# A change to a kernel

A Trainium2 kernel in raw Bass. Each change is traced through the code before it is run; then its result is given, and at the end why.

## The inputs

From the reference program:

~~~python
D_MODEL = 2048
BATCH = 1
SEQ = 256
DEPTH = 2
CHUNK = 64
N_A = DEPTH // 2
N_B = DEPTH - N_A
POOL_WINDOWS = (2, 4, 8, 16)
N_POOL_GROUPS = len(POOL_WINDOWS)
POOL_GC = D_MODEL // N_POOL_GROUPS
HEAD_DIM = 64
N_HEADS = D_MODEL // HEAD_DIM
KV_HEADS = N_HEADS // 8
GROUP = N_HEADS // KV_HEADS
WINDOW = 128
WIN_CHUNKS = WINDOW // CHUNK
ROT_DIM = HEAD_DIM // 4
ROPE_THETA = 500000.0
D_FF = ((8 * D_MODEL // 3 + 255) // 256) * 256
EPS = 1e-5
NEG = -1e30
kernel_name = "yoco_pool_swa_sink_hybrid"
_drawn_inputs = setup_inputs
def setup_inputs(seed: int = 0) -> dict:
    key = jax.random.key(seed)
    ks = jax.random.split(key, 16)
    f32 = jnp.float32
    D, F = D_MODEL, D_FF
    nrm = lambda k, shape, fan: jax.random.normal(k, shape, f32) * (fan ** -0.5)
    gain = lambda k, shape: 1.0 + 0.02 * jax.random.normal(k, shape, f32)
    return {
        "x": jax.random.normal(ks[0], (BATCH, SEQ, D), f32),
        "pool_norm": gain(ks[1], (N_A, D)),
        "pool_w": nrm(ks[2], (N_A, N_POOL_GROUPS, POOL_GC, POOL_GC), POOL_GC),
        "pool_b": 0.02 * jax.random.normal(ks[3], (N_A, N_POOL_GROUPS, POOL_GC), f32),
        "pool_scale": 0.5 + 0.1 * jax.random.normal(ks[4], (N_A, D), f32),
        "kv_norm": gain(ks[5], (D,)),
        "w_kv": nrm(ks[6], (D, 2 * KV_HEADS * HEAD_DIM), D),
        "attn_norm": gain(ks[7], (N_B, D)),
        "w_q": nrm(ks[8], (N_B, D, N_HEADS * HEAD_DIM), D),
        "sinks": jax.random.normal(ks[9], (N_B, N_HEADS), f32),
        "w_o": nrm(ks[10], (N_B, N_HEADS * HEAD_DIM, D), N_HEADS * HEAD_DIM),
        "ffn_norm": gain(ks[11], (DEPTH, D)),
        "w_gate": nrm(ks[12], (DEPTH, D, F), D),
        "w_up": nrm(ks[13], (DEPTH, D, F), D),
        "w_down": nrm(ks[14], (DEPTH, F, D), F),
        "final_norm": gain(ks[15], (D,)),
    }
def setup_inputs(seed=0):
    import zlib
    import numpy as np
    out = dict(_drawn_inputs(seed))
    spreads = {}
    factors = {'pool_norm': 5.41,
     'pool_b': 4.382,
     'kv_norm': 8.0,
     'attn_norm': 8.0,
     'sinks': 8.0,
     'ffn_norm': 2.925,
     'final_norm': 2.751}
    for name, (base, spread) in spreads.items():
        noise = np.random.default_rng([zlib.crc32(name.encode()), seed]).standard_normal(out[name].shape)
        drawn = base * np.exp(spread * noise) if base else spread * noise
        out[name] = __import__('jax').numpy.asarray(drawn.astype(out[name].dtype))
    for name, factor in factors.items():
        out[name] = (out[name] * factor).astype(out[name].dtype)
    return out
~~~

## The kernel

This version passes the check below. Parts that the changes do not touch are left out, as marked.

~~~python
from contextlib import ExitStack
import numpy as np
import concourse.bass as bass
from concourse import mybir
F32 = mybir.dt.float32
F32R = mybir.dt.float32r
ALU = mybir.AluOpType
ACT = mybir.ActivationFunctionType
AX_X = mybir.AxisListType.X
P = 128
D = 2048
S = 256
F = 5632
C = 512
T = S // P
KD = D // P
KF = F // P
NBLK = D // C
NFB = F // C
WINDOWS = (2, 4, 8, 16)
CHUNK = 64
NCH = S // CHUNK
DH = 64
GROUPS = 4
HPG = 8
PAIRS = HPG // 2
ROT = DH // 4
THETA = 500000.0
EPS = 1e-5
SCALE = DH ** -0.5
BANDW = P + max(WINDOWS)
RING = 4
LOADS_D = [(4 * i, 2, 2) for i in range(KD // 4)]
LOADS_F = [(4 * i, 2, 2) for i in range(8)] + [(32 + 3 * i, 2, 1) for i in range(4)]
def units_of(loads):
    out = []
    for k0, a, b in loads:
        out += [(k0, a, 0), (k0 + a, b, a * C)]
    return out
UNITS_D = units_of(LOADS_D)
UNITS_F = units_of(LOADS_F)
UD, UF = len(UNITS_D), len(UNITS_F)
LAP_POOL = 0
LAP_GU = [1, 44]
LAP_DOWN = [23, 66]
LAP_KV = 35
LAP_Q = 36
LAP_O = 40
JOB_GU = [4, 39]
JOB_DOWN = [26, 61]
JOB_KV = 30
JOB_Q = 31
JOB_O = 35
FILL_POOL, HI_POOL = 0, 0
FILL_DOWN, HI_DOWN = 4, 4
FILL_G = 5
FILL_Q = 3
FILL_O, HI_O = FILL_G + GROUPS * FILL_Q, 5
TURNED = 3
TURNED_O = 2
QUAD = 32
BLK_DOWN = [4, 12]
BLK_O = 8
WARM, KEEP = 21, 4
O_FIRST = [(0, i) for i in range(6)] + [(1, i) for i in range(6)] + [(0, 6), (0, 7), (1, 6), (1, 7)]
G_POOL, G_FFN0, G_FFN1, G_KV, G_ATTN = range(5)
def trunk(nc, x, pool_w, pool_rows, pool_scale, w_kv, w_q, w_o, w_gate, w_up, w_down, final_norm,
# ... lines 68 to 70 left out
    gate_v = [rows(w_gate[l]) for l in range(2)]
    up_v = [rows(w_up[l]) for l in range(2)]
# ... lines 73 to 77 left out
    with ExitStack() as ctx:
        top = [(nc.sbuf_base + 31) // 32 * 32]
        def at(name, shape, dt, offset):
            return nc.alloc_sbuf_tensor_at(name, shape, dt, offset=offset)
        def place(name, shape, dt):
            size = 4 * int(np.prod(shape[1:]))
            offset = top[0]
            top[0] += (size + 31) // 32 * 32
            return at(name, shape, dt, offset), offset
        h, _ = place("h", [P, T, D], F32)
        hT_hi, o_hi = place("hT_hi", [P, KF, S], F32R)
        hT_lo, o_lo = place("hT_lo", [P, KF, S], F32R)
        hT_f = at("hT_f", [P, KF, S], F32, o_lo)
        quad = at("quad", [P, T, C], F32, o_hi + 4 * (KF - 8) * S)
        xT_hi, o_xhi = place("xT_hi", [P, KD, S], F32R)
        xT_lo, o_xlo = place("xT_lo", [P, KD, S], F32R)
        xT_f = at("xT_f", [P, KD, S], F32, o_xlo)
        raw, _ = place("raw", [P, RING, 4 * C], F32)
        w_hi, _ = place("w_hi", [P, RING, 2 * C], F32R)
        w_lo, _ = place("w_lo", [P, RING, 2 * C], F32R)
# ... lines 98 to 145 left out
        acc = ctx.enter_context(nc.psum_tensor("acc", [P, 8, C], F32))
        TURN, WORK = 4, 6
        MIX = (WORK, TURN, WORK, WORK)
        def sem(name):
            return ctx.enter_context(nc.semaphore(name))
        raw_in = [sem(f"raw_in{i}") for i in range(RING)]
        hi_ready = sem("hi_ready")
        unit_ready = sem("unit_ready")
        unit_used = sem("unit_used")
        job_out = sem("job_out")
# ... lines 156 to 159 left out
        xt_hi = sem("xt_hi")
        xt_lo = sem("xt_lo")
        quad_full = sem("quad_full")
        at_full = sem("at_full")
        at_hi = sem("at_hi")
        at_lo = sem("at_lo")
        v_full = [sem(f"v_full{e}") for e in range(2)]
# ... lines 167 to 207 left out
        res_ready1 = sem("res_ready1")
        res_ready2 = sem("res_ready2")
        out_done = sem("out_done")
        def pair_bank(pair, t):
            return acc[:, bass.ds(2 * pair + t, 1), :].rearrange("p a n -> p (a n)")
        block = ctx.enter_context(nc.Block())
        @block.sync
        def _(sp):
            for t in range(T):
# ... lines 217 to 219 left out
                if t == 0:
                    sp.dma_start(band[:, 0:1, :], bands[:, 0:1, :]).then_inc(band0_in, 16)
            sp.dma_start(gains[:, :, :], gain_cols).then_inc(gains_in, 16)
            def load(lap, i, w, k0, tiles, col):
                ready = 8 * lap + 2 * i - 2 * RING + 2
                if not isinstance(ready, int) or ready > 0:
                    sp.wait_ge(unit_ready, ready)
                slot = i % RING
                sp.dma_start(raw[:, slot, 0:tiles * C].rearrange("p (k n) -> p k n", k=tiles),
                             w[:, k0:k0 + tiles, bass.ds(col, C)]).then_inc(raw_in[slot], 16)
            def load_gate_up(l, j):
                for m, w in enumerate((gate_v[l], up_v[l])):
                    for i, (k0, a, b) in enumerate(LOADS_D):
                        load(LAP_GU[l] + 2 * j, 4 * m + i, w, k0, a + b, j * C)
            def load_down(l, b):
                for i, (k0, a, c) in enumerate(LOADS_F):
                    load(LAP_DOWN[l] + 3 * b, i, down_v[l], k0, a + c, b * C)
# ... lines 237 to 241 left out
            for g in range(1, NBLK):
# ... lines 243 to 245 left out
                if g == 2:
                    sp.dma_start(sink[:, :], sink_rows).then_inc(small_in, 16)
                    sp.dma_start(ropes[:, :, :, :], rope).then_inc(small_in, 16)
            with sp.Fori(0, NFB) as j:
                load_gate_up(0, j)
            with sp.Fori(0, NBLK) as b:
                load_down(0, b)
            for i, (k0, a, c) in enumerate(LOADS_D):
# ... lines 254 to 260 left out
            with sp.Fori(2, NBLK) as b:
                for i, (k0, a, c) in enumerate(LOADS_D):
                    load(LAP_O + b, i, o_v, k0, a + c, b * C)
            with sp.Fori(0, NFB) as j:
                load_gate_up(1, j)
            with sp.Fori(0, NBLK) as b:
                load_down(1, b)
            for t in range(T):
# ... lines 269 to 273 left out
                sp.dma_start(out_v[:, t, 0:2 * C], res[:, t, 0:2 * C]).then_inc(out_done, 16)
            sp.wait_ge(out_done, 6 * 16)
        @block.scalar
        def _(ac):
            def round_hi(lap, i, tiles, off, gain=None, k0=0):
                if i % 2 == 0:
                    ac.wait_ge(raw_in[(i // 2) % RING], 16 * (lap + i // 8 + 1))
                used = 8 * lap + i - RING + 1
                if not isinstance(used, int) or used > 0:
                    ac.wait_ge(unit_used, used)
                slot = raw[:, (i // 2) % RING, off:off + tiles * C]
                if gain is None:
# ... lines 286 to 324 left out
            def act_hi(l, j):
                ac.wait_ge(at_full, NFB * l + j + 1)
                nc.scalar.activation(hT_hi[:, bass.ds(4 * j, 4), :], hT_f[:, bass.ds(4 * j, 4), :],
                                     ACT.Copy).then_inc(at_hi, 1)
# ... lines 329 to 336 left out
            def squares(job, c, blk):
                ac.wait_ge(job_out, job + 1)
                for t in range(T):
                    if not isinstance(blk, int) or blk + t > 0:
                        ac.wait_ge(sq_done, 2 * blk + t)
                    else:
                        ac.wait_ge(warm, 1)
                    nc.scalar.activation(sqdump[:, :], hblk[:, t, :], ACT.Square,
                                         accum_out=sumsq[:, t, bass.ds(c, 1)]).then_inc(sq_done, 1)
            def root(n, t=None):
                cols = slice(0, T) if t is None else slice(t, t + 1)
                ac.wait_ge(total_ready, n + 1)
                nc.scalar.activation(rms[:, cols], total[:, cols], ACT.Sqrt, bias=eps[:, :],
                                     scale=1.0 / D).then_inc(rms_ready, 1)
            def gate_out(l, j):
                job = JOB_GU[l] + 2 * j
                ac.wait_ge(unit_used, 8 * (LAP_GU[l] + 2 * j) + UD)
                if isinstance(j, int):
                    ac.wait_ge(r_ready, 3 + 2 * l)
                    ac.wait_ge(h_stored, [4, 12][l])
# ... lines 357 to 383 left out
                    mix_hi_part((i + 1) // 2 if i == 1 else (i - 1) // 2)
            turn_hi(FILL_POOL, xT_hi, 0, G_FFN0)
            squares(0, 0, 0)
            def gate_up(l, j, first):
                lap = LAP_GU[l] + 2 * j
                for i in range(2 * UD):
                    k0, tiles, off = UNITS_D[i % UD]
                    round_hi(lap, i, tiles, off)
                    if first and l == 0:
                        if i == 1 or i == 3:
                            c = i // 2 + 1
# ... lines 395 to 407 left out
                        act_hi(l, j - 1)
                    if i == 10:
                        gate_out(l, j)
            def down(l, b, first):
                lap = LAP_DOWN[l] + 3 * b
                for i, (k0, tiles, off) in enumerate(UNITS_F):
                    round_hi(lap, i, tiles, off)
# ... lines 415 to 420 left out
                    if not first and i == 5:
                        squares(JOB_DOWN[l] + b - 1, b - 1, BLK_DOWN[l] + b - 1)
            gate_up(0, 0, True)
            with ac.Fori(1, NFB) as j:
                gate_up(0, j, False)
            for b in range(NBLK):
                down(0, b, b == 0)
            def exps(item):
# ... lines 429 to 498 left out
            for g in range(GROUPS):
                for i, (k0, tiles, off) in enumerate(UNITS_D):
                    round_hi(LAP_Q + g, i, tiles, off, G_ATTN, k0)
                    if i == 2:
                        ac.wait_ge(unit_used, 8 * (LAP_Q + g))
                        if g == 0:
                            ac.wait_ge(r_ready, 4)
                            for half, t in ((0, 1), (1, 0)):
# ... lines 507 to 522 left out
            for n, (job, i) in enumerate(O_FIRST):
                k0, tiles, off = UNITS_D[i]
                round_hi(LAP_O, n, tiles, (n % 2) * 2 * C)
                if n == 2:
                    ac.wait_ge(unit_used, 8 * LAP_O)
                    ac.wait_ge(t_full[1], FILL_G + FILL_Q * 2 + 1)
                    q_out(JOB_Q + 3, q)
                if n < 6:
# ... lines 531 to 543 left out
                        turn_hi(FILL_O, xT_hi, 8, G_FFN1)
                        squares(JOB_O + 2, 2, BLK_O + 2)
            gate_up(1, 0, True)
            with ac.Fori(1, NFB) as j:
                gate_up(1, j, False)
            ac.wait_ge(sq_done, 2 * BLK_DOWN[1])
            nc.scalar.activation(sqdump[:, 0:1], eps[:, :], ACT.Sqrt).then_inc(warm, 1)
            ac.wait_ge(warm, 2)
# ... lines 552 to 560 left out
        @block.vector
        def _(ve):
            def split_lo(lap, i, tiles, off, gain=None, k0=0):
                ve.wait_ge(hi_ready, 8 * lap + i + 1)
                slot = raw[:, (i // 2) % RING, off:off + tiles * C]
                if gain is None:
                    nc.vector.tensor_tensor(w_lo[:, i % RING, 0:tiles * C], slot,
# ... lines 568 to 618 left out
            def h_turn(l, c, pbs):
                for pb in pbs:
                    src = hblk[pb * QUAD:(pb + 1) * QUAD, :, :].rearrange("r t (k q c) -> r t k q c", k=4, q=4)
                    for q in range(4):
                        dst = xT_f[q * QUAD:(q + 1) * QUAD, 4 * c:4 * c + 4, :].rearrange(
                            "c k (t b r) -> c t k b r", t=T, b=4)
                        last = nc.vector.transpose(dst[:, :, :, pb, :], src[:, :, :, q, :])
                    if pb == 3:
                        last.then_inc(xt_full, 1)
            def x_lo_part(l, c, gain=None):
                ve.wait_ge(xt_hi, TURNED * l + c + 1)
                if gain is None:
                    last = nc.vector.tensor_tensor(xT_lo[:, 4 * c:4 * c + 4, :], xT_f[:, 4 * c:4 * c + 4, :],
                                                   xT_hi[:, 4 * c:4 * c + 4, :].bitcast(F32), ALU.subtract)
                else:
                    for k in range(4 * c, 4 * c + 4):
                        last = lo_of(xT_lo, xT_hi, xT_f[:, k, :], gain, k)
                last.then_inc(xt_lo, 1)
            def residual_out(pair, c, used, blk, fill=None, turned=0):
                ve.wait_ge(unit_used, used)
                hblk_free(blk, fill, turned)
                for t in range(T):
                    last = nc.vector.tensor_tensor(hblk[:, t, :], pair_bank(pair, t), h[:, t, bass.ds(c * C, C)],
                                                   ALU.add)
                last.then_inc(job_out, 1)
# ... lines 644 to 646 left out
            def invert(n):
                ve.wait_ge(rms_ready, n + 1)
                nc.vector.reciprocal(r[:, :], rms[:, :]).then_inc(r_ready, 1)
            def up_out(l, j):
                job = JOB_GU[l] + 2 * j + 1
                pair = (JOB_GU[l] + 1) % 2
                ve.wait_ge(unit_used, 8 * (LAP_GU[l] + 2 * j) + 2 * UD)
                ve.wait_ge(job_out, job)
                for t in range(T):
                    last = nc.vector.scalar_tensor_tensor(out=act[:, t, :], in0=acc[:, 2 * pair + t, :],
# ... lines 657 to 703 left out
            def quad_turn(l, j, t):
                ve.wait_ge(job_out, JOB_GU[l] + 2 * j + 2)
                last = nc.vector.transpose(quad[:, t, :], act[:, t, :])
                if t == T - 1:
                    last.then_inc(quad_full, 1)
            def act_lo(l, j):
                ve.wait_ge(at_hi, NFB * l + j + 1)
                nc.vector.tensor_tensor(hT_lo[:, 4 * j:4 * j + 4, :], hT_f[:, 4 * j:4 * j + 4, :],
                                        hT_hi[:, 4 * j:4 * j + 4, :].bitcast(F32), ALU.subtract).then_inc(at_lo, 1)
            def gate_up(l, j, first):
                lap = LAP_GU[l] + 2 * j
                for i in range(2 * UD):
                    k0, tiles, off = UNITS_D[i % UD]
                    split_lo(lap, i, tiles, off)
# ... lines 718 to 725 left out
                            turn_lo(HI_POOL + 3, xT_lo, xT_hi, 12, G_FFN0)
                    if first and l == 1:
                        if i == 2:
                            residual_out((JOB_O + 3) % 2, 3, 8 * LAP_GU[1], BLK_O + 3, FILL_O)
                        if i == 5:
                            turn_lo(HI_O + 1, xT_lo, xT_hi, 12, G_FFN1)
                    if first and i == 6:
                        sum_up(3 if l == 0 else BLK_O + 3)
                    if first and i == 8:
                        invert(2 + 2 * l)
                        ve.wait_ge(r_ready, 3 + 2 * l)
                    if not first and i == 2:
                        up_out(l, j - 1)
                    if not first and i in (3, 4):
                        quad_turn(l, j - 1, i - 3)
                    if not first and i == 14:
                        act_lo(l, j - 1)
            def down(l, b, first):
                lap = LAP_DOWN[l] + 3 * b
                for i, (k0, tiles, off) in enumerate(UNITS_F):
# ... lines 746 to 751 left out
                        act_lo(l, NFB - 1)
                    if not first and i == 2:
                        pair = (JOB_DOWN[l] + b - 1) % 2
                        residual_out(pair, b - 1, 8 * lap, BLK_DOWN[l] + b - 1, None,
                                     b - 1 if l == 0 else 0)
                        if l == 0:
                            ve.wait_ge(job_out, JOB_DOWN[0] + b)
                    if not first and 3 <= i < 7 and l == 0:
                        h_turn(0, b - 1, [i - 3])
                    if not first and i == 9 and l == 0:
                        x_lo_part(0, b - 1)
            for j in range(NFB):
                gate_up(0, j, j == 0)
            for b in range(NBLK):
                down(0, b, b == 0)
            def row_stats(item):
# ... lines 768 to 831 left out
            for i, (k0, tiles, off) in enumerate(UNITS_D):
                split_lo(LAP_KV, i, tiles, off, G_KV, k0)
                if i == 2:
                    residual_out((JOB_DOWN[0] + 3) % 2, 3, 8 * LAP_KV, BLK_DOWN[0] + 3, None, TURNED)
                if i == 5:
                    turn_lo(HI_DOWN, xT_lo, xT_hi, 12)
                if i == 6:
# ... lines 839 to 870 left out
            for b in range(2, NBLK):
                for i, (k0, tiles, off) in enumerate(UNITS_D):
                    split_lo(LAP_O + b, i, tiles, off)
                    if b == 3 and i in (4, 7):
                        x_lo_part(1, i // 6, G_FFN1)
                    if b == 2 and i == 0:
                        residual_out(JOB_O % 2, 0, 8 * LAP_O + 14, BLK_O, FILL_DOWN)
                        ve.wait_ge(job_out, JOB_O + 1)
                    if b == 2 and i == 4:
                        residual_out((JOB_O + 1) % 2, 1, 8 * LAP_O + 16, BLK_O + 1, None, TURNED + 1)
                        ve.wait_ge(job_out, JOB_O + 2)
                    if i < 4:
                        h_turn(1, b - 2, [i])
                    if b == 3 and i == 5:
                        residual_out((JOB_O + 2) % 2, 2, 8 * (LAP_O + 3), BLK_O + 2, None, TURNED + TURNED_O)
            for j in range(NFB):
                gate_up(1, j, j == 0)
            down(1, 0, True)
            with ve.Fori(1, NBLK) as b:
                down(1, b, False)
# ... lines 891 to 919 left out
            first_cols, second_cols = slice(0, C // 2), slice(C // 2, C)
            done = finish(0, [(slice(0, C), pair_bank(last_pair, 0), (tile0_done, 1))], 0)
            finish(1, [(first_cols, pair_bank(last_pair, 1), (half0_done, 1)),
                       (second_cols, acc[:, TURN, 0:C // 2], (unit_used, 8 * LAP_DOWN[1] + NBLK * UF))], done)
        @block.tensor
        def _(te):
            def product(lap, i, at_hi, at_lo, k0, tiles, pair, first, last_unit, tokens=range(T), item=None):
                te.wait_ge(unit_ready, 8 * lap + i + 1)
                w = i % RING
                for kk in range(tiles):
                    k = k0 + kk
# ... lines 931 to 1004 left out
            pool_job(3)
            te.wait_ge(job_out, 3)
            turn(hblk, FILL_POOL + 2)
            def gate_up(l, j, first):
                lap = LAP_GU[l] + 2 * j
                for m in range(2):
                    job = JOB_GU[l] + 2 * j + m
                    pair_free(job)
# ... lines 1013 to 1024 left out
            def down(l, b, first):
                job = JOB_DOWN[l] + b
                pair_free(job)
                if first:
                    te.wait_ge(at_lo, NFB * l + NFB - 1)
                for u, (k0, tiles, _) in enumerate(UNITS_F):
                    if first and k0 + tiles > KF - 4:
                        te.wait_ge(at_lo, NFB * (l + 1))
                    product(LAP_DOWN[l] + 3 * b, u, hT_hi, hT_lo, k0, tiles, job % 2, u == 0, u == UF - 1)
            gate_up(0, 0, True)
            with te.Fori(1, NFB) as j:
                gate_up(0, j, False)
            down(0, 0, True)
            with te.Fori(1, NBLK) as b:
                down(0, b, False)
# ... lines 1040 to 1153 left out
                        te.wait_ge(job_out, JOB_O + 3)
                        turn(hblk, FILL_O)
            gate_up(1, 0, True)
            with te.Fori(1, NFB) as j:
                gate_up(1, j, False)
            down(1, 0, True)
            with te.Fori(1, NBLK - 1) as b:
                down(1, b, False)
# ... lines 1162 to 1260 left out
def kernel(x, pool_norm, pool_w, pool_b, pool_scale, kv_norm, w_kv, attn_norm, w_q, sinks, w_o,
# ... lines 1262 to 1278 left out
    args = {n[:-3]: nc.dram_tensor(n, a.shape, mybir.dt.from_np(a.dtype), kind="ExternalInput").ap()
# ... lines 1280 to 1282 left out
    out = nc.dram_tensor("out", (1, S, D), F32, kind="ExternalOutput").ap()
# ... lines 1284 to 1286 left out
~~~

## The check

Each version is built for the chip and then run in the instruction-level simulator with its race detector on. The run must end, and the outputs must be finite and agree with the reference within bounds. A version can fail by a data race, a semaphore race, a deadlock, NaN or inf, wrong values, a read of memory that it has not written, or a refusal by the build. The simulator fills memory that was never written with NaN and refuses most reads of bytes that still belong to an earlier tile.

## Change 1, to the kernel above

~~~diff
--- before.py
+++ after.py
@@ -1,4 +1,5 @@
 from contextlib import ExitStack
+from dataclasses import dataclass
 import numpy as np
 import concourse.bass as bass
 from concourse import mybir
@@ -40,12 +41,32 @@
 UNITS_D = units_of(LOADS_D)
 UNITS_F = units_of(LOADS_F)
 UD, UF = len(UNITS_D), len(UNITS_F)
-LAP_POOL = 0
-LAP_GU = [1, 44]
-LAP_DOWN = [23, 66]
-LAP_KV = 35
-LAP_Q = 36
-LAP_O = 40
+SUM_TURNS = NFB - 2
+SUM_UNITS = 19
+@dataclass
+class Lap:
+    n: object
+    layers: int
+    def __add__(self, k):
+        return Lap(self.n + k, self.layers)
+    def units(self, i=0):
+        return 8 * self.n + ((SUM_UNITS - 16) * SUM_TURNS * self.layers + i)
+    def loads(self, slot):
+        return self.n + (-1 if slot < 2 else 1) * SUM_TURNS * self.layers
+LAP_POOL = Lap(0, 0)
+LAP_GU = [Lap(1, 0), Lap(44, 1)]
+LAP_GU_END = [Lap(21, 1), Lap(64, 2)]
+LAP_DOWN = [Lap(23, 1), Lap(66, 2)]
+LAP_KV = Lap(35, 1)
+LAP_Q = Lap(36, 1)
+LAP_O = Lap(40, 1)
+SUM_ORDER = ["B11", ("gate", 2), ("gate", 3), "B21", ("gate", 4), "T1", ("gate", 5), ("gate", 6), ("gate", 7), "T2",
+             ("up", 2), "T3", "T4", ("up", 3), "B22", ("up", 4), ("up", 5), ("up", 6), ("up", 7)]
+AT = {u: n for n, u in enumerate(SUM_ORDER)}
+HALF = {"B11": (0, 0), "B21": (0, 2 * C), "T1": (1, 0), "T2": (1, 0), "T3": (0, 0), "T4": (0, 2 * C), "B22": (1, 2 * C)}
+LOADED = {("gate", 2): (2, 1), ("gate", 4): (3, 1), ("gate", 6): (2, 2),
+          ("up", 2): (3, 2), ("up", 4): (2, 3), ("up", 6): (3, 3)}
+P1, P5, P6, P7 = 4, 5, 6, 7
 JOB_GU = [4, 39]
 JOB_DOWN = [26, 61]
 JOB_KV = 30
@@ -89,6 +110,11 @@
         hT_lo, o_lo = place("hT_lo", [P, KF, S], F32R)
         hT_f = at("hT_f", [P, KF, S], F32, o_lo)
         quad = at("quad", [P, T, C], F32, o_hi + 4 * (KF - 8) * S)
+        xsum = at("xsum", [P, 4, S], F32, o_hi + 4 * (KF - 8) * S)
+        s_hi = at("s_hi", [P, 4, 2, P], F32R, o_hi + 4 * (KF - 4) * S)
+        common = at("common", [P, T, C], F32, o_lo + 4 * (KF - 8) * S)
+        s_lo = at("s_lo", [P, 4, 2, P], F32R, o_lo + 4 * (KF - 4) * S)
+        s_f = at("s_f", [P, 4, 2, P], F32, o_lo + 4 * (KF - 4) * S)
         xT_hi, o_xhi = place("xT_hi", [P, KD, S], F32R)
         xT_lo, o_xlo = place("xT_lo", [P, KD, S], F32R)
         xT_f = at("xT_f", [P, KD, S], F32, o_xlo)
@@ -160,6 +186,13 @@
         xt_hi = sem("xt_hi")
         xt_lo = sem("xt_lo")
         quad_full = sem("quad_full")
+        s_step = sem("s_step")
+        s_rounded = sem("s_rounded")
+        t_sum = sem("t_sum")
+        p1_copied = sem("p1_copied")
+        common_step = sem("common_step")
+        gate_sum = sem("gate_sum")
+        sums_free = sem("sums_free")
         at_full = sem("at_full")
         at_hi = sem("at_hi")
         at_lo = sem("at_lo")
@@ -208,6 +241,13 @@
         res_ready1 = sem("res_ready1")
         res_ready2 = sem("res_ready2")
         out_done = sem("out_done")
+        def turn_lap(l, j):
+            return LAP_GU[l] if j == 0 else LAP_GU_END[l]
+        def sum_units(l, j):
+            return SUM_UNITS * j + ((LAP_GU[l] + 2).units() - SUM_UNITS)
+        def sum_loads(l, j, slot, n):
+            each = 1 if slot < 2 else 3
+            return each * j + ((LAP_GU[l] + 2).loads(slot) - each + n)
         def pair_bank(pair, t):
             return acc[:, bass.ds(2 * pair + t, 1), :].rearrange("p a n -> p (a n)")
         block = ctx.enter_context(nc.Block())
@@ -221,7 +261,7 @@
                     sp.dma_start(band[:, 0:1, :], bands[:, 0:1, :]).then_inc(band0_in, 16)
             sp.dma_start(gains[:, :, :], gain_cols).then_inc(gains_in, 16)
             def load(lap, i, w, k0, tiles, col):
-                ready = 8 * lap + 2 * i - 2 * RING + 2
+                ready = lap.units(2 * i - 2 * RING + 2)
                 if not isinstance(ready, int) or ready > 0:
                     sp.wait_ge(unit_ready, ready)
                 slot = i % RING
@@ -230,7 +270,20 @@
             def load_gate_up(l, j):
                 for m, w in enumerate((gate_v[l], up_v[l])):
                     for i, (k0, a, b) in enumerate(LOADS_D):
-                        load(LAP_GU[l] + 2 * j, 4 * m + i, w, k0, a + b, j * C)
+                        load(turn_lap(l, j), 4 * m + i, w, k0, a + b, j * C)
+            def load_sum_turn(l, j):
+                before = sum_units(l, j)
+                for slot, w, i, ready in ((0, gate_v[l], 0, -SUM_UNITS + AT["T4"] + 1),
+                                          (1, up_v[l], 0, -SUM_UNITS + AT["B22"] + 1),
+                                          (2, gate_v[l], 1, -SUM_UNITS + AT["up", 5] + 1),
+                                          (3, gate_v[l], 2, 0),
+                                          (2, gate_v[l], 3, AT["gate", 3] + 1),
+                                          (3, up_v[l], 1, AT["gate", 5] + 1),
+                                          (2, up_v[l], 2, AT["gate", 7] + 1),
+                                          (3, up_v[l], 3, AT["up", 3] + 1)):
+                    sp.wait_ge(unit_ready, before + ready)
+                    sp.dma_start(raw[:, slot, :].rearrange("p (k n) -> p k n", k=4),
+                                 w[:, 4 * i:4 * i + 4, bass.ds(j * C, C)]).then_inc(raw_in[slot], 16)
             def load_down(l, b):
                 for i, (k0, a, c) in enumerate(LOADS_F):
                     load(LAP_DOWN[l] + 3 * b, i, down_v[l], k0, a + c, b * C)
@@ -246,8 +299,10 @@
                 if g == 2:
                     sp.dma_start(sink[:, :], sink_rows).then_inc(small_in, 16)
                     sp.dma_start(ropes[:, :, :, :], rope).then_inc(small_in, 16)
-            with sp.Fori(0, NFB) as j:
-                load_gate_up(0, j)
+            load_gate_up(0, 0)
+            with sp.Fori(1, NFB - 1) as j:
+                load_sum_turn(0, j)
+            load_gate_up(0, NFB - 1)
             with sp.Fori(0, NBLK) as b:
                 load_down(0, b)
             for i, (k0, a, c) in enumerate(LOADS_D):
@@ -261,8 +316,10 @@
             with sp.Fori(2, NBLK) as b:
                 for i, (k0, a, c) in enumerate(LOADS_D):
                     load(LAP_O + b, i, o_v, k0, a + c, b * C)
-            with sp.Fori(0, NFB) as j:
-                load_gate_up(1, j)
+            load_gate_up(1, 0)
+            with sp.Fori(1, NFB - 1) as j:
+                load_sum_turn(1, j)
+            load_gate_up(1, NFB - 1)
             with sp.Fori(0, NBLK) as b:
                 load_down(1, b)
             for t in range(T):
@@ -277,8 +334,8 @@
         def _(ac):
             def round_hi(lap, i, tiles, off, gain=None, k0=0):
                 if i % 2 == 0:
-                    ac.wait_ge(raw_in[(i // 2) % RING], 16 * (lap + i // 8 + 1))
-                used = 8 * lap + i - RING + 1
+                    ac.wait_ge(raw_in[(i // 2) % RING], 16 * (lap.loads((i // 2) % RING) + i // 8 + 1))
+                used = lap.units(i - RING + 1)
                 if not isinstance(used, int) or used > 0:
                     ac.wait_ge(unit_used, used)
                 slot = raw[:, (i // 2) % RING, off:off + tiles * C]
@@ -350,7 +407,7 @@
                                      scale=1.0 / D).then_inc(rms_ready, 1)
             def gate_out(l, j):
                 job = JOB_GU[l] + 2 * j
-                ac.wait_ge(unit_used, 8 * (LAP_GU[l] + 2 * j) + UD)
+                ac.wait_ge(unit_used, turn_lap(l, j).units(UD))
                 if isinstance(j, int):
                     ac.wait_ge(r_ready, 3 + 2 * l)
                     ac.wait_ge(h_stored, [4, 12][l])
@@ -384,8 +441,41 @@
                     mix_hi_part((i + 1) // 2 if i == 1 else (i - 1) // 2)
             turn_hi(FILL_POOL, xT_hi, 0, G_FFN0)
             squares(0, 0, 0)
+            def sum_turn(l, j):
+                before = sum_units(l, j)
+                for n, unit in enumerate(SUM_ORDER):
+                    done = {0: -2, 1: -1, 2: 0, 3: 0}.get(n, n - RING + 1)
+                    ac.wait_ge(unit_used, before + done)
+                    if unit in HALF:
+                        slot, off = HALF[unit]
+                        if unit == "B11":
+                            ac.wait_ge(raw_in[0], 16 * sum_loads(l, j, 0, 1))
+                        elif unit == "B22":
+                            ac.wait_ge(raw_in[1], 16 * sum_loads(l, j, 1, 1))
+                        elif unit != "B21":
+                            ac.wait_ge(t_sum, 4 * j + (4 * SUM_TURNS * l - 4 + int(unit[1])))
+                    else:
+                        first_of = (unit[0], unit[1] // 2 * 2)
+                        slot, nth = LOADED[first_of]
+                        off = UNITS_D[unit[1]][2]
+                        if unit == first_of:
+                            ac.wait_ge(raw_in[slot], 16 * sum_loads(l, j, slot, nth))
+                    nc.scalar.activation(w_hi[:, n % RING, :], raw[:, slot, off:off + 2 * C],
+                                         ACT.Copy).then_inc(hi_ready, 1)
+                    if 7 <= n < 11:
+                        quad_move(l, j - 1, 2 * (n - 7))
+                        quad_move(l, j - 1, 2 * (n - 7) + 1)
+                    if n == 12:
+                        act_hi(l, j - 1)
+                    if n == 10:
+                        ac.wait_ge(job_out, 2 * j + JOB_GU[l])
+                        nc.scalar.activation(common[:, 0, :], acc[:, P1, :], ACT.Copy).then_inc(p1_copied, 1)
+                ac.wait_ge(gate_sum, SUM_TURNS * l + j)
+                for t in range(T):
+                    last = nc.scalar.activation(act[:, t, :], act[:, t, :], ACT.Silu, scale=r[:, t:t + 1])
+                last.then_inc(job_out, 1)
             def gate_up(l, j, first):
-                lap = LAP_GU[l] + 2 * j
+                lap = turn_lap(l, j)
                 for i in range(2 * UD):
                     k0, tiles, off = UNITS_D[i % UD]
                     round_hi(lap, i, tiles, off)
@@ -408,6 +498,9 @@
                         act_hi(l, j - 1)
                     if i == 10:
                         gate_out(l, j)
+                    if first and i == 14:
+                        ac.wait_ge(s_step, 5 * (l + 1))
+                        nc.scalar.activation(s_hi[:, :, :, :], s_f[:, :, :, :], ACT.Copy).then_inc(s_rounded, 1)
             def down(l, b, first):
                 lap = LAP_DOWN[l] + 3 * b
                 for i, (k0, tiles, off) in enumerate(UNITS_F):
@@ -421,8 +514,9 @@
                     if not first and i == 5:
                         squares(JOB_DOWN[l] + b - 1, b - 1, BLK_DOWN[l] + b - 1)
             gate_up(0, 0, True)
-            with ac.Fori(1, NFB) as j:
-                gate_up(0, j, False)
+            with ac.Fori(1, NFB - 1) as j:
+                sum_turn(0, j)
+            gate_up(0, NFB - 1, False)
             for b in range(NBLK):
                 down(0, b, b == 0)
             def exps(item):
@@ -500,7 +594,7 @@
                 for i, (k0, tiles, off) in enumerate(UNITS_D):
                     round_hi(LAP_Q + g, i, tiles, off, G_ATTN, k0)
                     if i == 2:
-                        ac.wait_ge(unit_used, 8 * (LAP_Q + g))
+                        ac.wait_ge(unit_used, (LAP_Q + g).units())
                         if g == 0:
                             ac.wait_ge(r_ready, 4)
                             for half, t in ((0, 1), (1, 0)):
@@ -524,7 +618,7 @@
                 k0, tiles, off = UNITS_D[i]
                 round_hi(LAP_O, n, tiles, (n % 2) * 2 * C)
                 if n == 2:
-                    ac.wait_ge(unit_used, 8 * LAP_O)
+                    ac.wait_ge(unit_used, LAP_O.units())
                     ac.wait_ge(t_full[1], FILL_G + FILL_Q * 2 + 1)
                     q_out(JOB_Q + 3, q)
                 if n < 6:
@@ -544,8 +638,9 @@
                         turn_hi(FILL_O, xT_hi, 8, G_FFN1)
                         squares(JOB_O + 2, 2, BLK_O + 2)
             gate_up(1, 0, True)
-            with ac.Fori(1, NFB) as j:
-                gate_up(1, j, False)
+            with ac.Fori(1, NFB - 1) as j:
+                sum_turn(1, j)
+            gate_up(1, NFB - 1, False)
             ac.wait_ge(sq_done, 2 * BLK_DOWN[1])
             nc.scalar.activation(sqdump[:, 0:1], eps[:, :], ACT.Sqrt).then_inc(warm, 1)
             ac.wait_ge(warm, 2)
@@ -561,7 +656,7 @@
         @block.vector
         def _(ve):
             def split_lo(lap, i, tiles, off, gain=None, k0=0):
-                ve.wait_ge(hi_ready, 8 * lap + i + 1)
+                ve.wait_ge(hi_ready, lap.units(i + 1))
                 slot = raw[:, (i // 2) % RING, off:off + tiles * C]
                 if gain is None:
                     nc.vector.tensor_tensor(w_lo[:, i % RING, 0:tiles * C], slot,
@@ -650,7 +745,7 @@
             def up_out(l, j):
                 job = JOB_GU[l] + 2 * j + 1
                 pair = (JOB_GU[l] + 1) % 2
-                ve.wait_ge(unit_used, 8 * (LAP_GU[l] + 2 * j) + 2 * UD)
+                ve.wait_ge(unit_used, turn_lap(l, j).units(2 * UD))
                 ve.wait_ge(job_out, job)
                 for t in range(T):
                     last = nc.vector.scalar_tensor_tensor(out=act[:, t, :], in0=acc[:, 2 * pair + t, :],
@@ -710,8 +805,101 @@
                 ve.wait_ge(at_hi, NFB * l + j + 1)
                 nc.vector.tensor_tensor(hT_lo[:, 4 * j:4 * j + 4, :], hT_f[:, 4 * j:4 * j + 4, :],
                                         hT_hi[:, 4 * j:4 * j + 4, :].bitcast(F32), ALU.subtract).then_inc(at_lo, 1)
+            def act_sums(l):
+                xa = xsum.rearrange("p (h k) (t s) -> p h k t s", h=2, t=T)
+                a11, a12, a21, a22 = (xa[:, h, :, t, :] for t in range(T) for h in range(2))
+                nc.vector.tensor_tensor(xsum[:, :, :], xT_hi[:, 0:4, :].bitcast(F32), xT_lo[:, 0:4, :].bitcast(F32),
+                                        ALU.add).then_inc(s_step, 1)
+                ve.wait_ge(s_step, 5 * l + 1)
+                nc.vector.tensor_tensor(s_f[:, 0, :, :], a21, a22, ALU.add).then_inc(s_step, 1)
+                nc.vector.tensor_tensor(s_f[:, 2, :, :], a11, a21, ALU.subtract).then_inc(s_step, 1)
+                ve.wait_ge(s_step, 5 * l + 2)
+                nc.vector.tensor_tensor(s_f[:, 1, :, :], s_f[:, 0, :, :], a11, ALU.subtract).then_inc(s_step, 1)
+                ve.wait_ge(s_step, 5 * l + 4)
+                nc.vector.tensor_tensor(s_f[:, 3, :, :], a12, s_f[:, 1, :, :], ALU.subtract).then_inc(s_step, 1)
+            def act_sums_lo(l):
+                ve.wait_ge(s_rounded, l + 1)
+                nc.vector.tensor_tensor(s_lo[:, :, :, :], s_f[:, :, :, :], s_hi[:, :, :, :].bitcast(F32),
+                                        ALU.subtract).then_inc(sums_free, 1)
+            def sum_turn(l, j):
+                before = sum_units(l, j)
+                c = SUM_TURNS * l + j - 1
+                gate, up = JOB_GU[l] % 2, (JOB_GU[l] + 1) % 2
+                halves = {name: raw[:, slot, off:off + 2 * C] for name, (slot, off) in HALF.items()}
+                for n, unit in enumerate(SUM_ORDER):
+                    ve.wait_ge(hi_ready, before + n + 1)
+                    if unit in HALF:
+                        src = halves[unit]
+                    else:
+                        off = UNITS_D[unit[1]][2]
+                        src = raw[:, LOADED[unit[0], unit[1] // 2 * 2][0], off:off + 2 * C]
+                    nc.vector.tensor_tensor(w_lo[:, n % RING, :], src, w_hi[:, n % RING, :].bitcast(F32),
+                                            ALU.subtract).then_inc(unit_ready, 1)
+                    if n == 0:
+                        ve.wait_ge(raw_in[1], 16 * sum_loads(l, j, 1, 1))
+                        nc.vector.tensor_tensor(halves["T1"], halves["T1"], halves["B11"],
+                                                ALU.subtract).then_inc(t_sum, 1)
+                    if n == 1 and j > 1:
+                        common_up(l, j - 1)
+                    if n == 3 and j > 1:
+                        common_out(l, j - 1)
+                    elif n == 3:
+                        up_out(l, j - 1)
+                    if n in (4, 5):
+                        quad_turn(l, j - 1, n - 4)
+                    if n == 7:
+                        ve.wait_ge(t_sum, 4 * c + 1)
+                        nc.vector.tensor_tensor(halves["T2"], halves["B22"], halves["T1"],
+                                                ALU.subtract).then_inc(t_sum, 1)
+                    if n == 8:
+                        ve.wait_ge(t_sum, 4 * c + 2)
+                        nc.vector.tensor_tensor(halves["T3"], halves["T2"], halves["B11"],
+                                                ALU.subtract).then_inc(t_sum, 1)
+                    if n == 9:
+                        nc.vector.tensor_tensor(halves["T4"], halves["B21"], halves["T2"],
+                                                ALU.subtract).then_inc(t_sum, 1)
+                    if n == 14:
+                        act_lo(l, j - 1)
+                    if n == 12:
+                        ve.wait_ge(unit_used, before + AT["gate", 7] + 1)
+                        ve.wait_ge(p1_copied, c + 1)
+                        nc.vector.tensor_tensor(act[:, 0, :], pair_bank(gate, 0), common[:, 0, :],
+                                                ALU.add).then_inc(common_step, 1)
+                    if n == 13:
+                        ve.wait_ge(unit_used, before + AT["T2"] + 1)
+                        ve.wait_ge(common_step, 4 * c + 1)
+                        nc.vector.tensor_tensor(common[:, 0, :], acc[:, P6, :], common[:, 0, :],
+                                                ALU.add).then_inc(common_step, 1)
+                    if n == 15:
+                        ve.wait_ge(unit_used, before + AT["T3"] + 1)
+                        ve.wait_ge(common_step, 4 * c + 2)
+                        nc.vector.tensor_tensor(common[:, 1, :], acc[:, P7, :], common[:, 0, :],
+                                                ALU.add).then_inc(common_step, 1)
+                    if n == 16:
+                        ve.wait_ge(unit_used, before + AT["T4"] + 1)
+                        ve.wait_ge(common_step, 4 * c + 3)
+                        nc.vector.tensor_tensor(act[:, 1, :], pair_bank(gate, 1), common[:, 1, :],
+                                                ALU.add).then_inc(gate_sum, 1)
+                    if n == 17:
+                        ve.wait_ge(gate_sum, c + 1)
+                        nc.vector.tensor_tensor(common[:, :, :], acc[:, P5:P5 + 1, :].to_broadcast([P, T, C]),
+                                                common[:, :, :], ALU.add).then_inc(sums_free, 1)
+            def common_up(l, j):
+                ve.wait_ge(unit_used, sum_units(l, j + 1))
+                ve.wait_ge(sums_free, (SUM_TURNS + 1) * l + j + 1)
+                up = (JOB_GU[l] + 1) % 2
+                nc.vector.tensor_tensor(common[:, :, :], acc[:, 2 * up:2 * up + 2, :], common[:, :, :],
+                                        ALU.add).then_inc(common_step, 1)
+            def common_out(l, j):
+                ve.wait_ge(common_step, 4 * (SUM_TURNS * l + j))
+                ve.wait_ge(job_out, JOB_GU[l] + 2 * j + 1)
+                for t in range(T):
+                    last = nc.vector.scalar_tensor_tensor(out=act[:, t, :], in0=common[:, t, :],
+                                                          scalar=r[:, t:t + 1], in1=act[:, t, :],
+                                                          op0=ALU.mult, op1=ALU.mult)
+                last.then_inc(job_out, 1)
             def gate_up(l, j, first):
-                lap = LAP_GU[l] + 2 * j
+                lap = turn_lap(l, j)
                 for i in range(2 * UD):
                     k0, tiles, off = UNITS_D[i % UD]
                     split_lo(lap, i, tiles, off)
@@ -726,7 +914,7 @@
                             turn_lo(HI_POOL + 3, xT_lo, xT_hi, 12, G_FFN0)
                     if first and l == 1:
                         if i == 2:
-                            residual_out((JOB_O + 3) % 2, 3, 8 * LAP_GU[1], BLK_O + 3, FILL_O)
+                            residual_out((JOB_O + 3) % 2, 3, LAP_GU[1].units(), BLK_O + 3, FILL_O)
                         if i == 5:
                             turn_lo(HI_O + 1, xT_lo, xT_hi, 12, G_FFN1)
                     if first and i == 6:
@@ -734,8 +922,13 @@
                     if first and i == 8:
                         invert(2 + 2 * l)
                         ve.wait_ge(r_ready, 3 + 2 * l)
+                    if first and i == 12:
+                        act_sums(l)
+                    if first and i == 15:
+                        act_sums_lo(l)
                     if not first and i == 2:
-                        up_out(l, j - 1)
+                        common_up(l, j - 1)
+                        common_out(l, j - 1)
                     if not first and i in (3, 4):
                         quad_turn(l, j - 1, i - 3)
                     if not first and i == 14:
@@ -752,7 +945,7 @@
                         act_lo(l, NFB - 1)
                     if not first and i == 2:
                         pair = (JOB_DOWN[l] + b - 1) % 2
-                        residual_out(pair, b - 1, 8 * lap, BLK_DOWN[l] + b - 1, None,
+                        residual_out(pair, b - 1, lap.units(), BLK_DOWN[l] + b - 1, None,
                                      b - 1 if l == 0 else 0)
                         if l == 0:
                             ve.wait_ge(job_out, JOB_DOWN[0] + b)
@@ -760,8 +953,10 @@
                         h_turn(0, b - 1, [i - 3])
                     if not first and i == 9 and l == 0:
                         x_lo_part(0, b - 1)
-            for j in range(NFB):
-                gate_up(0, j, j == 0)
+            gate_up(0, 0, True)
+            for j in range(1, NFB - 1):
+                sum_turn(0, j)
+            gate_up(0, NFB - 1, False)
             for b in range(NBLK):
                 down(0, b, b == 0)
             def row_stats(item):
@@ -832,7 +1027,7 @@
             for i, (k0, tiles, off) in enumerate(UNITS_D):
                 split_lo(LAP_KV, i, tiles, off, G_KV, k0)
                 if i == 2:
-                    residual_out((JOB_DOWN[0] + 3) % 2, 3, 8 * LAP_KV, BLK_DOWN[0] + 3, None, TURNED)
+                    residual_out((JOB_DOWN[0] + 3) % 2, 3, LAP_KV.units(), BLK_DOWN[0] + 3, None, TURNED)
                 if i == 5:
                     turn_lo(HI_DOWN, xT_lo, xT_hi, 12)
                 if i == 6:
@@ -874,17 +1069,19 @@
                     if b == 3 and i in (4, 7):
                         x_lo_part(1, i // 6, G_FFN1)
                     if b == 2 and i == 0:
-                        residual_out(JOB_O % 2, 0, 8 * LAP_O + 14, BLK_O, FILL_DOWN)
+                        residual_out(JOB_O % 2, 0, LAP_O.units(14), BLK_O, FILL_DOWN)
                         ve.wait_ge(job_out, JOB_O + 1)
                     if b == 2 and i == 4:
-                        residual_out((JOB_O + 1) % 2, 1, 8 * LAP_O + 16, BLK_O + 1, None, TURNED + 1)
+                        residual_out((JOB_O + 1) % 2, 1, LAP_O.units(16), BLK_O + 1, None, TURNED + 1)
                         ve.wait_ge(job_out, JOB_O + 2)
                     if i < 4:
                         h_turn(1, b - 2, [i])
                     if b == 3 and i == 5:
-                        residual_out((JOB_O + 2) % 2, 2, 8 * (LAP_O + 3), BLK_O + 2, None, TURNED + TURNED_O)
-            for j in range(NFB):
-                gate_up(1, j, j == 0)
+                        residual_out((JOB_O + 2) % 2, 2, (LAP_O + 3).units(), BLK_O + 2, None, TURNED + TURNED_O)
+            gate_up(1, 0, True)
+            for j in range(1, NFB - 1):
+                sum_turn(1, j)
+            gate_up(1, NFB - 1, False)
             down(1, 0, True)
             with ve.Fori(1, NBLK) as b:
                 down(1, b, False)
@@ -920,11 +1117,11 @@
             first_cols, second_cols = slice(0, C // 2), slice(C // 2, C)
             done = finish(0, [(slice(0, C), pair_bank(last_pair, 0), (tile0_done, 1))], 0)
             finish(1, [(first_cols, pair_bank(last_pair, 1), (half0_done, 1)),
-                       (second_cols, acc[:, TURN, 0:C // 2], (unit_used, 8 * LAP_DOWN[1] + NBLK * UF))], done)
+                       (second_cols, acc[:, TURN, 0:C // 2], (unit_used, LAP_DOWN[1].units(NBLK * UF)))], done)
         @block.tensor
         def _(te):
             def product(lap, i, at_hi, at_lo, k0, tiles, pair, first, last_unit, tokens=range(T), item=None):
-                te.wait_ge(unit_ready, 8 * lap + i + 1)
+                te.wait_ge(unit_ready, lap.units(i + 1))
                 w = i % RING
                 for kk in range(tiles):
                     k = k0 + kk
@@ -1005,8 +1202,59 @@
             pool_job(3)
             te.wait_ge(job_out, 3)
             turn(hblk, FILL_POOL + 2)
+            def sum_turn(l, j):
+                before = sum_units(l, j)
+                gate, up = JOB_GU[l] % 2, (JOB_GU[l] + 1) % 2
+                first_tok, second_tok = slice(0, P), slice(P, S)
+                def sum_product(n, dst, hi, lo, start, stop):
+                    te.wait_ge(unit_ready, before + n + 1)
+                    for kk in range(2):
+                        cols = slice(kk * C, (kk + 1) * C)
+                        x_hi, x_lo = hi(kk), lo(kk)
+                        nc.tensor.matmul(dst, x_hi, w_hi[:, n % RING, cols], start=start and kk == 0, stop=False)
+                        nc.tensor.matmul(dst, x_hi, w_lo[:, n % RING, cols], start=False, stop=False)
+                        last = nc.tensor.matmul(dst, x_lo, w_hi[:, n % RING, cols], start=False, stop=stop and kk == 1)
+                    last.then_inc(unit_used, 1)
+                def of_x(k0, tok):
+                    return (lambda kk: xT_hi[:, k0 + kk, tok]), (lambda kk: xT_lo[:, k0 + kk, tok])
+                def of_sum(form):
+                    return (lambda kk: s_hi[:, form, kk, :]), (lambda kk: s_lo[:, form, kk, :])
+                for n, unit in enumerate(SUM_ORDER):
+                    if unit == "B11":
+                        te.wait_ge(sums_free, j + (SUM_TURNS + 1) * l)
+                        sum_product(n, acc[:, P1, :], *of_x(0, first_tok), True, True)
+                    elif unit == "B21":
+                        sum_product(n, pair_bank(gate, 0), *of_x(2, first_tok), False, False)
+                    elif unit == "T1":
+                        sum_product(n, acc[:, P5, :], *of_sum(0), True, True)
+                    elif unit == "T2":
+                        sum_product(n, acc[:, P6, :], *of_sum(1), True, True)
+                    elif unit == "T3":
+                        sum_product(n, acc[:, P7, :], *of_sum(2), True, True)
+                    elif unit == "T4":
+                        sum_product(n, pair_bank(gate, 1), *of_x(2, second_tok), False, True)
+                    elif unit == "B22":
+                        sum_product(n, pair_bank(up, 0), *of_sum(3), False, False)
+                    else:
+                        m, u = unit
+                        if u == 2:
+                            te.wait_ge(job_out, 2 * j + (JOB_GU[l] + (0 if m == "up" else -1)))
+                        te.wait_ge(unit_ready, before + n + 1)
+                        for kk in range(2):
+                            k = UNITS_D[u][0] + kk
+                            cols = slice(kk * C, (kk + 1) * C)
+                            for t in range(T):
+                                tok = slice(t * P, (t + 1) * P)
+                                dst = pair_bank(up if m == "up" else gate, t)
+                                start = u == 2 and kk == 0
+                                stop = u == UD - 1 and kk == 1 and (m == "up" or t == 0)
+                                nc.tensor.matmul(dst, xT_hi[:, k, tok], w_hi[:, n % RING, cols], start=start, stop=False)
+                                nc.tensor.matmul(dst, xT_hi[:, k, tok], w_lo[:, n % RING, cols], start=False, stop=False)
+                                last = nc.tensor.matmul(dst, xT_lo[:, k, tok], w_hi[:, n % RING, cols], start=False,
+                                                        stop=stop)
+                        last.then_inc(unit_used, 1)
             def gate_up(l, j, first):
-                lap = LAP_GU[l] + 2 * j
+                lap = turn_lap(l, j)
                 for m in range(2):
                     job = JOB_GU[l] + 2 * j + m
                     pair_free(job)
@@ -1032,8 +1280,9 @@
                         te.wait_ge(at_lo, NFB * (l + 1))
                     product(LAP_DOWN[l] + 3 * b, u, hT_hi, hT_lo, k0, tiles, job % 2, u == 0, u == UF - 1)
             gate_up(0, 0, True)
-            with te.Fori(1, NFB) as j:
-                gate_up(0, j, False)
+            with te.Fori(1, NFB - 1) as j:
+                sum_turn(0, j)
+            gate_up(0, NFB - 1, False)
             down(0, 0, True)
             with te.Fori(1, NBLK) as b:
                 down(0, b, False)
@@ -1154,8 +1403,9 @@
                         te.wait_ge(job_out, JOB_O + 3)
                         turn(hblk, FILL_O)
             gate_up(1, 0, True)
-            with te.Fori(1, NFB) as j:
-                gate_up(1, j, False)
+            with te.Fori(1, NFB - 1) as j:
+                sum_turn(1, j)
+            gate_up(1, NFB - 1, False)
             down(1, 0, True)
             with te.Fori(1, NBLK - 1) as b:
                 down(1, b, False)
~~~

### Trace

1. Diff, in order.
 - `Lap`: counts `units(i) = 8n + 27*layers + i` and per-slot `loads`. New tables are `SUM_ORDER` (19 units), `AT`, `HALF`, `LOADED`, and PSUM banks P1, P5, P6, P7 = 4..7.
 - SBUF aliases: `xsum` on `quad` (hT_hi tiles 36-39), `s_hi` on hT_hi 40-43, `common` on hT_lo 36-39, `s_lo`/`s_f` on hT_lo 40-43.
 - Semaphores: s_step, s_rounded, t_sum, p1_copied, common_step, gate_sum, sums_free.
 - Sync: turns 1..9 use `load_sum_turn`; turns 0 and 10 keep `load_gate_up`.
 - Scalar: `sum_turn`, plus a rounding of `s_f` at i==14 of the first turn; `round_hi` and `gate_out` counts go through Lap.
 - Vector: `act_sums`, `act_sums_lo`, `sum_turn`, `common_up`, `common_out`; turn 10 uses the last two.
 - Tensor: `sum_turn` for turns 1..9, then `gate_up(l, 10)`.

2. Is the algebra right? Blocks are A11 (token tile 0, k 0-1), A12, A21, A22, with B11, B21 from gate and B12, B22 from up. `s_f` holds S1 = A21+A22, S2 = S1-A11, S3 = A11-A21 in form 2 and S4 = A12-S2 in form 3. T1 = B12-B11, T2 = B22-T1, T3 = T2-B11 = B22-B12, T4 = B21-T2. Gate 0 = P1+P2. common0 = P1+P6, common1 = that + P7, and gate 1 adds A22*T4. Adding P5 to both gives the two up parts, with S4*B22 in up bank 0. This is Winograd's scheme, correct in sign.

3. Unit counts. Turn 0 of layer 0 covers units 8..23. `sum_units(0,1) = 19 + 24 - 19 = 24`. Turn 9 has before = 176 and ends at 195. `LAP_GU_END[0].units() = 168 + 27 = 195`. The counts agree.

4. Load counts. Before turn 1 each slot has 3 loads. `sum_loads(0,1,2,1) = 3+3-3+1 = 4`. A sum turn makes one load in slots 0 and 1 and three in slots 2 and 3, against two in an old turn, so -1 and +1 per turn match `loads`.

5. Raw slots. The slot 0 reload waits for T4's split (n=12): -19+13 = -6, which at j=1 is 18, past units 16 and 17 that used slot 0. Slot 1 waits past B22, slot 2 past up 5, slot 3 past up 7. At turn 10, `load` waits for 189, 191, 193, 195; the last readers of slots 0..3 are n = 12, 14, 16, 18, that is 189, 191, 193, 195. These close exactly.

6. In-place T blocks. T1 overwrites B12 after `raw_in[1]`. T2 overwrites T1 at n=7, after T1 was rounded at n=5 (`hi_ready`). T3 overwrites B11 at n=8 after `t_sum` 4c+2. T4 overwrites B21 at n=9. Scalar waits `4j + 36l - 4 + k`, the same as 4c+k. No fault.

7. PSUM. Layer 0: gate banks 0,1, up 2,3; layer 1 the other way round; P banks 4..7. Tensor at B11 waits `sums_free >= j + 10l`, which includes turn j-1's read of P5 and, before it, those of P1, P6 and P7. Gate's start waits `job_out >= 2j+JOB-1` and up's `2j+JOB`, so earlier readers are done. No later unit in a bank sets start. Each vector op has at most one PSUM tensor input, as the Trainium skill's PSUM page demands.

8. SBUF aliases. `xsum` is last read before `act_sums_lo` passes `s_rounded`, then `quad_turn(0)` writes. `common` is read by `common_out(j-1)` at n=3, and scalar writes it at n=10 after `job_out >= 2j+JOB`. `quad_move(9)` writes hT_f 36-39 only in turn 10, after `common_out(9)` and the quad turn. Its hidden wait cannot be seen, but the data chain passes job_out and quad_full.

9. Waiting cycles? Vector n=12 wants unit_used before+9, n=16 wants +13, n=17 wants gate_sum, its own. Scalar n=10 wants the job from vector n=3, whose need is scalar's previous Silu. No cycle is printed. The extra int-only waits in `gate_out(l,10)` are for values long reached.

10. The w ring inside sum turns. Slots are `n % RING`, restarting at 0 each turn, while 19 % 4 = 3. The previous turn left slot 0 to n=16, slot 1 to n=17, slot 2 to n=18, slot 3 to n=15. Scalar's `done = {0: -2, 1: -1, 2: 0, 3: 0}` waits before-2 (n=16 used), before-1 (n=17), before (n=18). For n>=4 the wait n-3 frees n-4. Entry from turn 0, where the ring was aligned, is only stricter. Turns 1..9 are covered.

11. Does the exit to turn 10 have the same shift? `gate_up(0, 10, False)` calls `round_hi(lap, 0, ...)` with `used = lap.units(i - RING + 1)` = 195-3 = 192. Slot 0 was last taken by n=16, absolute unit 192, whose completion brings unit_used to 193. The wait is one short. i=1 waits 193, needs 194 (n=17). i=2 waits 194, needs 195 (n=18). i=3 waits 195, needs only 192.

12. Is the slot really `i % RING`? The destination in `round_hi` is in left-out lines, but `split_lo` prints `w_lo[:, i % RING, ...]` and `product` prints `w = i % RING`, so w_hi must be filled there. The w_lo write alone has the hazard too: it waits only for `hi_ready` 196.

13. Could another wait cover it? Scalar before i=0: n=18 waited 176+15 = 191; the Silu waits `gate_sum`, whose vector op at n=16 waited unit_used >= 189. `raw_in[0]` depends on unit_ready 189. None reaches unit_used 193. Tensor's matmuls of up 5 read `w_hi[:, 0]` and `w_lo[:, 0]`, starting after unit_ready 193, with nothing ordering them before the scalar write. When unit 191 ends, the wait for 192 opens just as tensor starts unit 192, so overlap is likely in practice as well.

14. Ranking. The earlier turns appear clean. The first fault met is at the exit from layer 0's turn 9: scalar overwrites w_hi slot 0 (then 1 and 2) while tensor may still read up 5, 6, 7. Wrong values could follow, but the detector should report the unordered write and read first. Forecast: a data race.

Verdict before the run: it fails with a data race (chance of passing: 4 in 100).

### Result

The version failed with a data race.

~~~text
RaceCondition: Single-core race (core 0)
WRITE(w_hi_63) without proper synchronization with prior op READ(w_hi_63) which is PE instruction #2029, but this WRITE is only synchronized with PE instructions through #2023.
Prior Instruction I-5849 :  PE Matmult out=[dt.float32@acc_set+1536:[[4096, 128], [1, 512]]] in=[dt.float32r@w_hi_63_set:[[4096, 128], [1, 512]], dt.float32r@xT_lo_60_set+2688:[[4096, 128], [1, 128]]] start_tensor_calc=False stop_tensor_calc=False tile_size=(128, 128) tile_position=(0, 0) 
Current Instruction I-1059 : ACT Activation wait:S[unit_used]>=192 out=[dt.float32r@w_hi_63_set:[[4096, 128], [1, 1024]]] in=[dt.float32@raw_62_set:[[8192, 128], [1, 1024]], 0, 1, 0] func=ActivationFunctionType.Copy  update:S[hi_ready]++1
~~~

## Trying a fix

Steps 10 to 13 already found this. The ACT write waits for `unit_used` 192, which ends with PE #2023, unit up 4. PE #2029 reads `w_hi` slot 0 with `xT_lo` offset 2688 = 10 * 256 + 128, hence k = 10, token tile 1: up 5, absolute unit 193. Turn 10 must wait 193, 194 and 195 for its first three units.

~~~diff
--- before.py
+++ after.py
@@ -479,4 +479,6 @@
                 for i in range(2 * UD):
                     k0, tiles, off = UNITS_D[i % UD]
+                    if not first and i < SUM_UNITS % RING:
+                        ac.wait_ge(unit_used, lap.units(i + 1 - SUM_UNITS % RING))
                     round_hi(lap, i, tiles, off)
                     if first and l == 0:
~~~

The added waits are 193, 194, 195 in layer 0 and 564, 565, 566 in layer 1, matching the last users of slots 0, 1, 2; slot 3 already waits enough. Vector's `w_lo` writes follow through `hi_ready`. Tensor can finish those units without turn 10, so no cycle arises. Later laps are aligned again. The remaining risk is a hidden wait in left-out lines such as `quad_move`, or a second fault behind this one in later code. Chance of passing: 82 in 100.

The patched version passed the check.

The run confirms that with the three added waits the simulator finds no race, and that the values hold; the patched version was not run on a chip. This cures the fault: 193, 194 and 195 are exactly the last uses of slots 0, 1 and 2. The older, lower wait stays in `round_hi`, redundant for these units. Only the unsafe overlap is given up, and the sum turns stay whole. No printed place needs the same mend. One number above is off by one: counted from zero, as in step 11, up 5 is absolute unit 192, and 193 is the value of `unit_used` when it ends. The waits are the right ones.

## Why change 1 failed

The rule that decides the case: a slot may be refilled only after its last reader has finished, so where one engine reads it and another writes it, as PE and ACT do here, some wait before the write must cover that reader. It comes from the code and the message.

Before the change every printed run of units was 8, 16 or 24 long (24 for each block of `down`), all multiples of `RING`, so the unit four back always held the same slot and the formula in `round_hi` was exact.

On a chip the rounding could overwrite weights still being read: the Trainium skill's architecture page calls unsynced concurrent access to the same memory a real hazard (not run).

The trace in hindsight. The forecast was right, and by the true cause. Steps 10 and 11 decided it, and they hold: 19 % 4 = 3, and a wait for 192 stands against a need of 193. The load waits of step 5 and the load counts of step 4 hold as well. Step 12 inferred the `w_hi` slot from printed `w_lo` and `product` lines; the message agrees, since the write starts at offset 0. Step 8 left `quad_move`'s wait unseen; the pass of the patched version settles for the simulator that no race shows there. Step 13's answer, that no other wait covers the write, is confirmed by "only synchronized with PE instructions through #2023". The `w_lo` hazard that step 12 named goes with the same waits, through `hi_ready`.

To carry over. When a loop body with a new number of units reuses a ring indexed from zero each turn, compute length modulo ring size and recheck the slot-reuse waits at entry, between turns and at exit into the old code, slot by slot.
